# A change to a kernel

A Trainium2 kernel in raw Bass. Each change is traced through the code before it is run; then its result is given, and at the end why.

## The inputs

From the reference program:

~~~python
D_MODEL = 1024
BATCH = 1
SEQ = 2048
DEPTH = 1
DEC_BATCH = 8
DEC_SEQ = 16
PAST_LEN = 1024
CHUNK = 64
D_MIX = D_MODEL
D_A = D_MIX // 2
A_GROUPS = 4
A_GROUP_DIM = D_A // A_GROUPS
GMLP_CHUNK = 128
D_B = D_MIX - D_A
B_HEADS = 8
B_HEAD_DIM = D_B // B_HEADS
CONV_WIDTH = 4
LRU_C = 8.0
N_GROUPS = 4
EXPERTS_PER_GROUP = 8
N_EXPERTS = N_GROUPS * EXPERTS_PER_GROUP
TOP_K_INNER = 2
D_EXPERT = D_MODEL // 2
MOE_BLOCK = 128
EPS = 1e-6
kernel_name = "hymba_gmlp_rglru_hier_moe_stream_step"
~~~

The reference program's inputs, by name, type and shape:

~~~text
x_prompt: float32 [1, 2048, 1024]
x_sample: float32 [8, 16, 1024]
state_conv: float32 [1, 8, 3, 512]
state_rglru: float32 [1, 8, 512]
norm1_g: float32 [1, 1024]
w_in: float32 [1, 1024, 2048]
gmlp_ln_g: float32 [1, 512]
gmlp_ln_b: float32 [1, 512]
gmlp_w_s: float32 [1, 4, 128, 128]
gmlp_b_s: float32 [1, 4, 128]
conv_w: float32 [1, 4, 512]
conv_b: float32 [1, 512]
lru_w_a: float32 [1, 8, 64, 64]
lru_b_a: float32 [1, 8, 64]
lru_w_x: float32 [1, 8, 64, 64]
lru_b_x: float32 [1, 8, 64]
lru_lambda: float32 [1, 512]
w_out: float32 [1, 1024, 1024]
norm2_g: float32 [1, 1024]
router_group_w: float32 [1, 1024, 4]
router_group_b: float32 [1, 4]
router_expert_w: float32 [1, 1024, 32]
router_expert_b: float32 [1, 32]
expert_w_gate: float32 [1, 32, 1024, 512]
expert_w_up: float32 [1, 32, 1024, 512]
expert_w_down: float32 [1, 32, 512, 1024]
final_norm_g: float32 [1024]
~~~

## The kernel

This version passes the check below. Parts that the changes do not touch are left out, as marked.

~~~python
from contextlib import ExitStack
import concourse.bass as bass
from concourse import mybir
ALU = mybir.AluOpType
ACT = mybir.ActivationFunctionType
AX = mybir.AxisListType
F32 = mybir.dt.float32
U32 = mybir.dt.uint32
I32 = mybir.dt.int32
BF16 = mybir.dt.bfloat16
P = 128
D = 1024
KD = D // P
DA = 512
NC = DA // P
GT = 2
G = GT * P
SEQ = 2048
NPG = SEQ // G
STREAMS, FRAMES = 8, 16
NTOK = SEQ + STREAMS * FRAMES
NTILE = NTOK // P
TAPS = 4
NG, EPG = 4, 8
NE = NG * EPG
DE = 512
KE = DE // P
SIZES = (180, 156, 140, 132, 128)
CH = SIZES[0]
R1 = CH - P
RT = 64
CPE = -(-NTOK // CH)
SLOTS = CPE * CH
TMIN = 66
NW = NE + 1
EPS = 1e-6
GELU_C = 0.7978845608028654
BANKS = 8
BANK = 512
N_PAD = 96
RG = 4
LH = P // 2
DW = D + 16
FAR = 65536
class PsumJobs:
    def __init__(self, segments, begins):
        self.first, self.per, self.where = {}, {}, {}
        done = [0] * BANKS
        for name, times, jobs in segments:
            per = [0] * BANKS
            fresh = 0
            for job in jobs:
# ... lines 53 to 56 left out
                per[b] += 1
            self.first[name], self.per[name] = [d - begins.get(name, 0) * p for d, p in zip(done, per)], per
            done = [d + times * p for d, p in zip(done, per)]
    def bank(self, seg, job):
        return self.where[seg, job][0]
    def before(self, seg, it, job):
        b, u = self.where[seg, job]
        return it * self.per[seg][b] + (self.first[seg][b] + u)
def group_jobs(tiles, prev, ahead, plain=False):
    jobs = []
    for t in range(2):
        jobs += [f"xb{t}"] + ([f"lp{t - 1}"] if 0 < t <= prev else [])
        jobs += [f"h2T{t}a", f"h2T{t}b"] if t < prev else []
    jobs += (["lg0"] if prev else []) + ["v0"] + (["lp1"] if prev > 1 else [])
    jobs += [f"v{t}" for t in range(1, tiles)] + (["lg1"] if prev > 1 else [])
    jobs += [f"ga{c}" for c in range(NC)] + ["gg0", "gg1"] + (["pf"] if prev else [])
    jobs += [f"s{t}" for t in range(tiles)] + ["u0", "u1"]
    jobs += [f"xT{j}" for j in range(4)] if ahead else []
    return jobs + (["p2", "p4", "p1", "p5", "p6", "p3", "p7@p2"] if not plain
                   else [f"o{t}{h}" for t in range(tiles) for h in range(2)])
PAIRS = range(KD // 2)
JOBS = PsumJobs([
    ("start", 1, ["gb0", "gb1"] + [f"xT{j}" for j in range(4)]),
    ("first", 1, group_jobs(GT, 0, GT, True)),
    ("loop", NPG - 2, group_jobs(GT, GT, GT)),
    ("final", 1, group_jobs(GT, GT, 1)),
# ... lines 83 to 88 left out
def squares(g, what, t):
    if what == "in":
        if isinstance(g, int) and g == 0:
            return t
        return (g - 1) * 2 * GT + GT + t
    if isinstance(g, int) and g >= NPG - 1:
        return (NPG - 1) * 2 * GT + GT + 1 + (g - NPG + 1) * GT + t
    return g * 2 * GT + 2 * GT + t
def hymba_step(nc, a):
    with ExitStack() as ctx:
        def sb(name, shape, dt=F32):
            return ctx.enter_context(nc.sbuf_tensor(name, shape, dt))
        def sem(name):
            return ctx.enter_context(nc.semaphore(name))
        acc = nc.dram_tensor("acc_rows", [NTOK, DW], F32).ap()
        mixed = nc.dram_tensor("w_mixed", [3, P, 4 * BANK], F32).ap()
        h2_rows = nc.dram_tensor("h2_rows", [NTOK, D], F32).ap()
        table = nc.dram_tensor("slot_table", [NE * SLOTS + CH, 2], U32).ap()
# ... lines 107 to 141 left out
        before = sb("before", [P, P], BF16)
# ... lines 143 to 227 left out
        ps = [ctx.enter_context(nc.psum_tensor(f"ps{b}", [P, BANK], F32)) for b in range(BANKS)]
# ... lines 229 to 287 left out
        w_loaded = [[sem(f"w_loaded{i}{x}") for x in ("gu", "d")] for i in range(2)]
        ix_loaded = sem("ix_loaded")
        xg_loaded = sem("xg_loaded")
        sg_ready = sem("sg_ready")
        nx_loaded = sem("nx_loaded")
# ... lines 293 to 312 left out
        def wait(eng, s, value):
            if not (isinstance(value, int) and value <= 0):
                eng.wait_ge(s, value)
        def wait_full(eng, seg, it, job):
            eng.wait_ge(psum_full[JOBS.bank(seg, job)], JOBS.before(seg, it, job) + 1)
            return ps[JOBS.bank(seg, job)]
        def wait_free(eng, seg, it, job):
            wait(eng, psum_read[JOBS.bank(seg, job)], JOBS.before(seg, it, job))
            return ps[JOBS.bank(seg, job)]
        def wait_out(eng, seg, it, job):
            eng.wait_ge(psum_read[JOBS.bank(seg, job)], JOBS.before(seg, it, job) + 1)
        def full(seg, job):
            return psum_full[JOBS.bank(seg, job)]
        def read(seg, job):
            return psum_read[JOBS.bank(seg, job)]
        pads = iter(range(N_PAD))
        def carry(eng):
            n = next(pads)
            return eng.tensor_tensor(pad[:, n:n + 1], mhalf[:, 0:1], mhalf[:, 0:1], ALU.mult)
        N_CONST = 12
        def size_ends(eng):
            return [0] + [eng.value_load(plan[0:1, 2 * P + k:2 * P + k + 1], min_val=2 * k + 4, max_val=P - 2)
                          for k in range(len(SIZES))]
        def rest_width(size):
            return RT // 2 if size - P <= RT // 2 else RT
        block = ctx.enter_context(nc.Block())
        @block.sync
        def _(sp):
            def load_x(g, t, dst, s):
                sp.dma_start(dst[:, t], a["x"].rearrange("(n p) d -> n p d", p=P)[bass.ds(g * GT + t, 1)]
                             .rearrange("a p d -> p (a d)")).then_inc(s[t], 16)
# ... lines 344 to 347 left out
            def load_w(lo, n, s):
                sp.dma_start(w_in_v[:, :, lo:lo + n], win[:, :, lo:lo + n]).then_inc(s, 16)
# ... lines 350 to 398 left out
            def quarter(i, j):
                return a["w_out"].rearrange("(k p) n -> p k n", p=P)[:, 4 * i:4 * i + 4, j * BANK:(j + 1) * BANK]
            def load_q(s, src):
                sp.dma_start(w_q[s], src).then_inc(wo_loaded[s], 16)
            def load_mixed(s, i):
                sp.dma_start(w_flat[s], mixed[i]).then_inc(wo_loaded[s], 16)
            for s, (i, j) in ((3, (0, 0)), (2, (0, 1)), (1, (1, 0)), (0, (1, 1))):
                load_q(s, quarter(i, j))
            def keep_mixed():
                sp.wait_ge(mix_ready, 2)
                sp.dma_start(mixed[1], w_flat[2]).then_inc(wo_loaded[2], 16)
                sp.wait_ge(mix_ready, 4)
                sp.dma_start(mixed[0], w_flat[0]).then_inc(wo_loaded[0], 16)
                sp.dma_start(mixed[2], w_flat[1]).then_inc(wo_loaded[1], 16)
                sp.wait_ge(wo_loaded[2], 32)
                load_q(2, quarter(0, 0))
                sp.wait_ge(wo_loaded[0], 32)
                load_q(0, quarter(1, 0))
            def rows(dst, g, t):
                n = g * GT + t
                return dst[0:NTOK].rearrange("(n p) d -> n p d", p=P)[bass.ds(n, 1)].rearrange("a p d -> p (a d)")
            def group(seg, it, g, nxt, tiles):
                for t in range(nxt):
                    if t == 0:
                        wait_full(sp, seg, it, "xT3")
                    load_x(g + 2, t, xa, xa_loaded)
                def store_x1(t, job):
                    wait_out(sp, seg, it, job)
                    sp.dma_start(rows(acc, g, t)[:, 0:D], xr[:, t]).then_inc(acc_stored[t], 16)
                if seg in ("loop", "final"):
                    wait_full(sp, seg, it, "p2")
                    load_mixed(0, 0)
                    wait_full(sp, seg, it, "p4")
                    load_q(1, quarter(1, 1))
                    wait_full(sp, seg, it, "p1")
                    load_mixed(2, 1)
                    if seg == "final":
                        wait_full(sp, seg, it, "p5")
                        load_q(3, quarter(0, 1))
                    wait_full(sp, seg, it, "p6")
                    load_q(0, quarter(1, 0))
                    if seg != "final":
                        wait_full(sp, seg, it, "p3")
                        load_mixed(1, 2)
                    store_x1(0, "p3")
                    wait_full(sp, seg, it, "p7")
                    load_q(2, quarter(0, 0))
                    store_x1(1, "p7")
                else:
                    for t in range(tiles):
                        store_x1(t, f"o{t}1")
                for t in range(tiles):
                    sp.wait_ge(h2_ready[t], g + 1)
                    sp.dma_start(rows(h2_rows, g, t), h2[:, t]).then_inc(h2_stored[t], 16)
            def next_xr(seg, it, g, tiles):
                for t in range(tiles):
                    sp.wait_ge(h2_stored[t], 16 * g)
                    sp.wait_ge(acc_stored[t], 16 * g)
                    load_x(g, t, xr, xr_loaded)
            group("first", 0, 0, GT, GT)
            sp.dma_start(g2c[:], a["norm2_g"].rearrange("a (k p) -> p k a", p=P), allow_slow_non_contiguous=True).then_inc(g2c_loaded, 16)
            keep_mixed()
# ... lines 461 to 466 left out
            group("final", 0, NPG - 1, 0, GT)
            sp.wait_ge(halo_ready, 1 + NPG)
            sp.dma_start(a["conv_p"], xbT[:, :, 0:TAPS - 1]).then_inc(state_out, 16)
            sp.wait_ge(h_ready, NPG)
            sp.dma_start(a["h_p"], hlast[:]).then_inc(state_out, 16)
            next_xr("last", 0, NPG, 1)
            sp.wait_ge(vn_ready, GT * NPG + 1)
            sp.dma_start(a["v_s"], vn[:, 0]).then_inc(state_out, 16)
            wait_out(sp, "last", 0, "xb1")
            for c in range(NC):
                sp.dma_start(a["conv_s"][:, c], xbs[:, c, :, FRAMES:FRAMES + TAPS - 1]).then_inc(state_out, 16)
            sp.wait_ge(h_ready, NPG + 1)
            sp.dma_start(a["h_s"], h0s[:]).then_inc(state_out, 16)
            wait_full(sp, "last", 0, "u1")
            def gate_up(e, i):
                for dst, src in ((wg_e[i], a["w_gate"]), (wu_e[i], a["w_up"])):
                    sp.dma_start(dst, src.rearrange("e (k p) f -> e p k f", p=P)[bass.ds(e, 1)]
                                 .rearrange("a p k f -> p (a k) f")).then_inc(w_loaded[i][0], 16)
            def down(e, i):
                sp.dma_start(wd_e[i], a["w_down"].rearrange("e (f p) d -> e p f d", p=P)[bass.ds(e, 1)]
                             .rearrange("a p f d -> p (a f) d")).then_inc(w_loaded[i][1], 16)
            gate_up(0, 0)
            group("last", 0, NPG, 0, 1)
            down(0, 0)
            sp.wait_ge(xn_ready, GT * NPG + 1)
            sp.dma_start(g1b[:], a["final_g"].broadcast_to([P, D])).then_inc(fg_loaded, 16)
            sp.wait_ge(acc_stored[0], 16 * (NPG + 1))
            sp.wait_ge(h2_stored[0], 16 * (NPG + 1))
            wait_out(sp, "early", 0, "plan")
            chunks = sp.value_load(plan[0:1, 2 * P + len(SIZES) - 1:2 * P + len(SIZES)], min_val=2 * len(SIZES) + 2, max_val=P - 2)
            def expert(q):
                return sp.value_load(plan[0:1, bass.ds(q, 1)], min_val=0, max_val=NE - 1)
            e = expert(1)
            gate_up(e, 1)
            down(e, 1)
            e = expert(2)
            wait_full(sp, "early", 0, "lgu")
            gate_up(e, 0)
            wait_full(sp, "early", 0, "rs")
            down(e, 0)
            e = expert(3)
            wait_full(sp, "chunk", 1, f"gu{KE - 1}")
            gate_up(e, 1)
            wait_full(sp, "chunk", 1, "rs")
            down(e, 1)
            with sp.Fori(4, chunks, 2) as q:
                for i in range(2):
                    e = expert(q + i)
                    wait_full(sp, "chunk", q + i - 2, f"gu{KE - 1}")
                    gate_up(e, i)
                    wait_full(sp, "chunk", q + i - 2, "rs")
                    down(e, i)
            sp.wait_ge(state_out, 16 * (NC + 4))
            for t in range(GT):
                n = NPG + (t == 0)
                sp.wait_ge(acc_stored[t], 16 * n)
                sp.wait_ge(h2_stored[t], 16 * n)
        @block.gpsimd
        def _(pool):
            def made(ins, s=const_pool):
                ins.then_inc(s, 1)
# ... lines 528 to 549 left out
            def root(col, n):
                pool.wait_ge(sq_ready, n + 1)
                carry(pool)
                nc.gpsimd.tensor_scalar(rstd[:, col:col + 1], ssq[:, col:col + 1], 1.0 / D, EPS, ALU.mult,
                                        ALU.add).then_inc(rs_link, 1)
                pool.wait_ge(rs_link, n + 1)
                nc.gpsimd.tensor_tensor(rstd[:, col:col + 1], rstd[:, col:col + 1], mhalf[:, 0:1],
                                        ALU.pow).then_inc(rs_ready, 1)
# ... lines 558 to 574 left out
            def scatter(n, t):
                pool.wait_ge(slot_ready, n + 1)
                carry(pool)
                for k in range(2):
                    pool.indirect_dma_start(table, bass.IndirectOffsetOnAxis(ap=slot[:, t, k:k + 1], axis=0),
                                            pay[:, t, k, :], None).then_inc(scattered, 16)
            def mix():
                wait_full(pool, "first", 0, "o11")
                nc.gpsimd.tensor_tensor(w_flat[3], w_flat[2], w_flat[3], ALU.subtract).then_inc(mix_ready, 1)
                nc.gpsimd.tensor_tensor(w_flat[2], w_flat[0], w_flat[2], ALU.subtract).then_inc(mix_ready, 1)
                pool.wait_ge(mix_ready, 1)
                nc.gpsimd.tensor_tensor(w_flat[0], w_flat[0], w_flat[3], ALU.subtract).then_inc(mix_ready, 1)
                pool.wait_ge(mix_ready, 3)
                nc.gpsimd.tensor_tensor(w_flat[1], w_flat[1], w_flat[0], ALU.subtract).then_inc(mix_ready, 1)
            def gather(h, tokens=NTOK):
                n = half_rows[h]
                pool.indirect_dma_start(xg[0:n, h, :], None, h2_rows[0:tokens],
                                        bass.IndirectOffsetOnAxis(ap=idx_in[0:n, h, 0:1], axis=0),
                                        bounds_check=tokens - 1, oob_is_err=False).then_inc(xg_loaded, 16)
            def early_index():
                pool.wait_ge(scattered, 16 * 2 * GT * NPG)
                pool.dma_start(idx_in[:, 0, :], table[0:P]).then_inc(ix_loaded, 16)
            def early_rows():
                for t in range(GT):
                    pool.wait_ge(h2_stored[t], 16 * NPG)
                pool.wait_ge(q_ready, NPG + 1)
                pool.wait_ge(ix_loaded, 16)
                gather(0, SEQ)
            def group(g, tiles, prev, ahead):
                for t in range(tiles):
                    pool.wait_ge(var_ready, g * GT + t + 1)
                    carry(pool)
                    nc.gpsimd.tensor_scalar(vrs[:, t], vmv[:, t, :, 1], EPS, None, ALU.add).then_inc(vrs_link, 1)
                    pool.wait_ge(vrs_link, g * GT + t + 1)
                    nc.gpsimd.tensor_tensor(vrs[:, t], vrs[:, t], mhalf[:], ALU.pow).then_inc(vrs_ready, 1)
                for t in range(ahead):
                    root(t, squares(g + 1, "in", t))
                for t in range(prev):
                    scatter((g - 1) * GT + t, t)
                if ahead == 0:
                    early_index()
                for t in range(tiles):
                    root(GT + t, squares(g, "x1", t))
                if ahead == 0:
                    early_rows()
                if prev:
                    pool.wait_ge(scattered, 16 * 2 * GT * g)
                    pool.nop().then_inc(pay_free, 1)
# ... lines 623 to 631 left out
            def load_index_at(row, dst, s):
                pool.dma_start(dst[:, 0, :], table[bass.ds(row, P)]).then_inc(s, 16)
                pool.dma_start(dst[0:R1, 1, :], table[P:][bass.ds(row, R1)]).then_inc(s, 16)
            pool.dma_start(idx_in[0:R1, 1, :], table[P:CH]).then_inc(ix_loaded, 16)
            load_index_at(0, idx_nx, nx_loaded)
            for t in range(GT):
                pool.wait_ge(h2_stored[t], 16 * (NPG + (t == 0)))
                pool.wait_ge(acc_stored[t], 16 * (NPG + (t == 0)))
            wait_full(pool, "last", 0, "o01")
            pool.wait_ge(ix_loaded, 32)
            gather(1)
            wait_out(pool, "early", 0, "plan")
            chunks = pool.value_load(plan[0:1, 2 * P + len(SIZES) - 1:2 * P + len(SIZES)], min_val=2 * len(SIZES) + 2, max_val=P - 2)
            final_q = pool.value_load(plan[0:1, 2 * P + len(SIZES):2 * P + len(SIZES) + 1], min_val=2 * len(SIZES) + 1, max_val=P - 3)
            def load_index(q, dst, s):
                row = pool.value_load(plan[0:1, bass.ds(q + P, 1)], min_val=0, max_val=NE * SLOTS)
                load_index_at(row, dst, s)
            def carried(n):
                pool.wait_ge(moe_carry, n)
                carry(pool).then_inc(moe_carry, 1)
            def gather_rows():
                for h in range(2):
                    gather(h)
            pool.wait_ge(xg_loaded, 32)
            load_index(1, idx_in, ix_loaded)
            pool.wait_ge(ix_loaded, 64)
            wait_full(pool, "early", 0, "p3")
            wait_full(pool, "early", 0, "l1")
            gather_rows()
            load_index_at(0, idx_y, y_stored)
            pool.nop().then_inc(yrs_ready, 1)
            pool.nop().then_inc(moe_carry, 5)
            def fetch_rows():
                for h, n in enumerate(half_rows):
                    pool.indirect_dma_start(part[0:n, h, :], None, acc,
                                            bass.IndirectOffsetOnAxis(ap=idx_out[0:n, h, 0:1], axis=0),
                                            bounds_check=NTOK - 1, oob_is_err=False).then_inc(part_loaded, 16)
            def roots(n, halves=half_rows):
                pool.wait_ge(ysq_ready, 2 * n + 1 + len(halves))
                carried(7 * n + 3)
                nc.gpsimd.tensor_scalar(rstd[:, 0:2], ssq[:, 0:2], 1.0 / D, EPS, ALU.mult,
                                        ALU.add).then_inc(yms_ready, 1)
                pool.wait_ge(yms_ready, n)
                nc.gpsimd.tensor_tensor(rstd[:, 0:2], rstd[:, 0:2], mhalf[:, 0:2], ALU.pow).then_inc(yrs_ready, 1)
            def store_rows(n, c, done, halves=half_rows):
                pool.wait_ge(iy_ready, n)
                pool.wait_ge(yfin_ready, done)
                carried(c)
                for h, r in enumerate(halves):
                    pool.indirect_dma_start(a["y"], bass.IndirectOffsetOnAxis(ap=idx_y[0:r, h, 0:1], axis=0),
                                            yfin[h], None,
                                            bounds_check=NTOK - 1, oob_is_err=False).then_inc(y_stored, 16)
            def row_numbers(n):
                nc.gpsimd.tensor_copy(tok2[:, :, 0:1], idx_out[:, :, 0:1]).then_inc(tok_link, 1)
                pool.wait_ge(tok_link, n + 1)
                nc.gpsimd.tensor_tensor(tok2[:, :, 1:2], tok2[:, :, 0:1], far[:], ALU.add).then_inc(tok_ready, 1)
            def next_rows(q, c):
                pool.wait_ge(nx_loaded, 32 * q + 32)
                carried(c)
                nc.gpsimd.tensor_copy(idx_out[:], idx_nx[:]).then_inc(io_ready, 1)
                pool.wait_ge(io_ready, q + 1)
                carried(c + 1)
                fetch_rows()
                row_numbers(q)
            def more_rows(q, seg, c):
                pool.wait_ge(ix_loaded, 32 * q + 96)
                wait_full(pool, seg, q, "xT3")
                carried(c)
                gather_rows()
                load_index(q + 1, idx_nx, nx_loaded)
            def finish(q, more):
# ... lines 703 to 709 left out
                if more:
                    pool.wait_ge(xg_loaded, 32 * q + 64)
                    load_index(q + 2, idx_in, ix_loaded)
                roots(q)
                pool.wait_ge(part_stored, 32 * q)
# ... lines 715 to 720 left out
            pool.wait_ge(marks_ready, 3)
            pool.wait_ge(xg_loaded, 64)
            load_index(2, idx_in, ix_loaded)
            next_rows(0, 5)
            more_rows(0, "early", 7)
# ... lines 726 to 731 left out
            store_rows(chunks, 7 * chunks + 4, 2 * final_q + 1, half_rows[0:1])
            pool.wait_ge(xg_loaded, 32 * chunks + 32)
            pool.wait_ge(nx_loaded, 32 * chunks)
            pool.wait_ge(part_stored, 32 * final_q)
            pool.wait_ge(y_stored, 32 * chunks + 16)
        @block.tensor
        def _(pe):
            def inputs(seg, it, tiles, have):
                n = tiles * P
                pe.wait_ge(xn_ready, have)
                for j in range(4):
                    bank = wait_free(pe, seg, it, f"xT{j}")
                    for kk in range(2):
                        for t in range(tiles):
                            mm = pe.transpose(bank[:, kk * n + t * P:kk * n + (t + 1) * P],
                                              xa[:, t, (2 * j + kk) * P:(2 * j + kk + 1) * P], ident[:])
                    mm.then_inc(full(seg, f"xT{j}"), 1)
            def group(seg, it, g, tiles, prev, ahead):
                n = tiles * P
                def channels(kind, lo, p):
                    bank = wait_free(pe, seg, it, f"{kind}{p}")
                    for cc in range(2):
                        col = lo + (2 * p + cc) * P
                        for k in range(KD):
                            mm = pe.matmul(bank[:, cc * n:(cc + 1) * n], w_in_v[:, k, col:col + P], hT[:, k, 0:n],
                                           start=(k == 0), stop=(k == KD - 1))
                    mm.then_inc(full(seg, f"{kind}{p}"), 1)
                def first_use(s, count):
                    if seg == "first":
                        pe.wait_ge(s, count)
                first_use(xb_loaded, 16)
# ... lines 763 to 774 left out
                for t in range(tiles):
                    bank = wait_free(pe, seg, it, f"v{t}")
                    for k in range(KD):
                        if t == 1 and prev > 1 and k == 0:
                            halves(seg, it, 1)
                        if t == 1 and prev > 1 and k == 4:
                            fold_halves(seg, it, 1)
                        mm = pe.matmul(bank[:, :], hT[:, k, t * P:(t + 1) * P], w_in_v[:, k, DA:2 * DA],
                                       start=(k == 0), stop=(k == KD - 1))
                    mm.then_inc(full(seg, f"v{t}"), 1)
                if prev > 1 and tiles == 1:
                    halves(seg, it, 1)
                first_use(const_dma, 16 * N_CONST)
                for p in range(2):
                    banks = [wait_free(pe, seg, it, f"ga{2 * p + h}") for h in range(2)]
                    for cc in range(2):
                        c = 2 * p + cc
                        pe.wait_ge(xc_ready, NC * g + c + 1)
                        for h in range(2):
# ... lines 794 to 796 left out
                            if cc:
                                mm.then_inc(full(seg, f"ga{2 * p + h}"), 1)
                    if prev > 1 and tiles == 1 and p == 0:
                        fold_halves(seg, it, 1)
                first_use(w1_loaded[3], 16)
# ... lines 802 to 815 left out
                for p in range(2):
                    channels("u", 0, p)
                if ahead:
                    inputs(seg, it, ahead, (g + 1) * GT + ahead)
                if seg in ("loop", "final"):
                    products(seg, it, g)
                else:
                    where, counts = (((3, 2), (1, 0)), (1, 1, 1, 1)) if seg == "first" else \
                        (((2, 3), (0, 1)), (2 * NPG + 1, 2 * NPG - 1, 2 * NPG + 1, 2))
                    wait_out(pe, seg, it, "u1")
                    for x, count in enumerate(counts):
                        pe.wait_ge(wo_loaded[x], 16 * count)
                    for t in range(tiles):
                        for i in range(2):
                            if i:
                                pe.wait_ge(cat_ready, g + 1)
                            for h in range(2):
                                bank = wait_free(pe, seg, it, f"o{t}{h}")
                                for k in range(4):
                                    mm = pe.matmul(bank[:, :], catT[:, 4 * i + k, t * P:(t + 1) * P],
                                                   w_q[where[i][h]][:, k, :], start=(i == 0 and k == 0),
                                                   stop=(i == 1 and k == 3))
                                if i:
                                    mm.then_inc(full(seg, f"o{t}{h}"), 1)
                if ahead:
                    wait_out(pe, seg, it, "xT3")
            def products(seg, it, g):
                def product(job, lhs, s):
                    bank = wait_free(pe, seg, it, job)
                    for k in range(4):
                        mm = pe.matmul(bank[:, :], lhs[:, k, :], w_q[s][:, k, :], start=(k == 0), stop=(k == 3))
                    mm.then_inc(full(seg, job), 1)
# ... lines 848 to 880 left out
            def halves(seg, it, t):
                bank = wait_free(pe, seg, it, f"lp{t}")
                wait_out(pe, seg, it, f"h2T{t}b")
                for k in range(0, KD, 2):
                    for h in range(2):
                        mm = pe.matmul(bank[h * LH:(h + 1) * LH, 0:P], rw[:, k + h, :], h2T[:, k + h, :],
                                       start=(k == 0), stop=(k == KD - 2))
                mm.then_inc(full(seg, f"lp{t}"), 1)
            def fold_halves(seg, it, t):
                bank = wait_free(pe, seg, it, f"lg{t}")
                wait_out(pe, seg, it, f"lp{t}")
                pe.matmul(bank[:, 0:NG + NE], lgT[:], fold[:], start=True, stop=True).then_inc(full(seg, f"lg{t}"), 1)
            def logits(seg, it, t):
                bank = wait_free(pe, seg, it, f"lg{t}")
                wait_out(pe, seg, it, f"h2T{t}b")
                if seg == "tail":
                    pe.wait_ge(rwg_ready, 1)
                for k in range(KD):
                    mm = pe.matmul(bank[:, 0:NG + NE], h2T[:, k, :], rw[:, k, 0:NG + NE], start=(k == 0), stop=(k == KD - 1))
                mm.then_inc(full(seg, f"lg{t}"), 1)
            def count_places(seg, it, tiles, gp):
                bank = wait_free(pe, seg, it, "pf")
                n = tiles * NE
                pe.wait_ge(hot_ready, gp * GT + tiles)
                pe.matmul(bank[:, 0:n], before[:], picked[:, 0:tiles, :], start=True, stop=True)
                mm = pe.matmul(bank[:, n:2 * n], each[:], picked[:, 0:tiles, :], start=True, stop=True)
                mm.then_inc(full(seg, "pf"), 1)
            def keep_awake(n):
                for _ in range(n):
                    pe.matmul(ps[BANKS - 1][:, 0:P], ones[:, 0:P], ones[:, 0:P], start=True, stop=True)
# ... lines 911 to 920 left out
            wait_out(pe, "start", 0, "xT3")
            group("first", 0, 0, GT, 0, GT)
            pe.wait_ge(const_dve, 3)
            pe.wait_ge(fold_ready, 2)
            with pe.Fori(1, NPG - 1) as g:
                group("loop", g - 1, g, GT, GT, GT)
            group("final", 0, NPG - 1, GT, GT, 1)
            group("last", 0, NPG, 1, GT, 0)
            turn("tail", 0, 0, NPG)
            logits("tail", 0, 0)
            def columns(seg, q, n, size):
                pe.wait_ge(xg_loaded, 32 * n + 32)
                for j in PAIRS:
                    bank = wait_free(pe, seg, q, f"xT{j}")
                    for k in range(2):
                        for h, n in enumerate((P, TMIN) if size > P else (P,)):
                            at = k * (BANK // 2) + h * P
                            mm = pe.transpose(bank[:, at:at + n], xg[0:n, h, (2 * j + k) * P:(2 * j + k + 1) * P],
                                              ident[0:n, 0:n])
                    mm.then_inc(full(seg, f"xT{j}"), 1)
            def plan_rows():
                bank = wait_free(pe, "early", 0, "plan")
                pe.wait_ge(diag_ready, 1)
                for i in range(2):
                    mm = pe.matmul(bank[:, i * P:(i + 1) * P], ones[:, 0:P], diag[:, i, :], start=True, stop=True)
                mm.then_inc(full("early", "plan"), 1)
            def gate_up(seg, q, i, f, size, between=None):
                bank = wait_free(pe, seg, q, f"gu{f}")
                for m, w in enumerate((wg_e[i], wu_e[i])):
                    if m and between:
                        between()
                    for k in range(KD):
                        mm = pe.matmul(bank[:, m * CH:m * CH + size], w[:, k, f * P:(f + 1) * P],
                                       xTm[:, k, 0:size],
                                       start=(k == 0), stop=(k == KD - 1))
                mm.then_inc(full(seg, f"gu{f}"), 1)
            def rest_rows(seg, q, i, size):
                bank = wait_free(pe, seg, q, "rs")
                w = rest_width(size)
                n = D * w // P
                for f in range(KE):
                    for x in range(P // w):
                        mm = pe.matmul(bank[x * w:(x + 1) * w, 0:n], hTm[:, f, P:P + w], wd_e[i][:, f, x * n:(x + 1) * n],
                                       start=(f == 0), stop=(f == KE - 1))
                mm.then_inc(full(seg, "rs"), 1)
            def early_chunk():
                count_places("tail", 0, 1, NPG)
                pe.wait_ge(xg_loaded, 16)
                for j in PAIRS:
                    bank = wait_free(pe, "early", 0, f"p{j}")
                    for k in range(2):
                        mm = pe.transpose(bank[:, k * P:(k + 1) * P], xg[:, 0, (2 * j + k) * P:(2 * j + k + 1) * P], ident[:])
                    mm.then_inc(full("early", f"p{j}"), 1)
                pe.wait_ge(w_loaded[0][0], 32)
                wait_out(pe, "early", 0, "p3")
                for f in range(KE - 1):
                    gate_up("early", 0, 0, f, P)
                gate_up("early", 0, 0, KE - 1, P, plan_rows)
                wait_out(pe, "early", 0, f"gu{KE - 1}")
                pe.wait_ge(w_loaded[0][1], 16)
                for x in range(2):
                    rows = wait_free(pe, "early", 0, f"m{x}")
                    for f in range(KE):
                        mm = pe.matmul(rows[:, :], hTm[:, f, 0:P], wd_e[0][:, f, x * BANK:(x + 1) * BANK],
                                       start=(f == 0), stop=(f == KE - 1))
                    mm.then_inc(full("early", f"m{x}"), 1)
                pe.wait_ge(xg_loaded, 32)
                for j in range(2):
                    bank = wait_free(pe, "early", 0, f"l{j}")
                    for k in range(4):
                        kk = 4 * j + k
                        mm = pe.transpose(bank[:, k * TMIN:(k + 1) * TMIN], xg[0:TMIN, 1, kk * P:(kk + 1) * P],
                                          ident[0:TMIN, 0:TMIN])
                    mm.then_inc(full("early", f"l{j}"), 1)
                bank = wait_free(pe, "early", 0, "lgu")
                wait_out(pe, "early", 0, "l0")
                wait_out(pe, "early", 0, "l1")
                for k in range(KD):
                    for m, w in enumerate((wg_e[0], wu_e[0])):
                        mm = pe.matmul(bank[m * RT:(m + 1) * RT, :], xTm[:, k, P:P + RT], w[:, k, :],
                                       start=(k == 0), stop=(k == KD - 1))
# ... lines 1002 to 1014 left out
            def chunk(q, i, size):
                pe.wait_ge(w_loaded[i][0], 16 * (q - i) + 32)
                for f in range(KE):
                    gate_up("chunk", q, i, f, size)
                columns("chunk", q, q + 1, size)
                wait_out(pe, "chunk", q, f"gu{KE - 1}")
                pe.wait_ge(w_loaded[i][1], 8 * (q - i) + 16)
                def token_rows(job, lo, n):
                    bank = wait_free(pe, "chunk", q, job)
                    for f in range(KE):
                        mm = pe.matmul(bank[:, 0:n], hTm[:, f, 0:P], wd_e[i][:, f, lo:lo + n],
                                       start=(f == 0), stop=(f == KE - 1))
                    mm.then_inc(full("chunk", job), 1)
# ... lines 1028 to 1041 left out
        def _(act):
            def h2_columns(seg, it, t, gp, sq_n):
                if seg != "tail":
                    act.wait_ge(sq_ready, sq_n)
                for i, half in enumerate("ab"):
                    bank = wait_full(act, seg, it, f"h2T{t}{half}")
                    nc.scalar.copy(h2T[:, 4 * i:4 * i + 4, :], bank[:, :].rearrange("p (k n) -> p k n", k=4))\
                        .then_inc(read(seg, f"h2T{t}{half}"), 1)
            def halves(seg, it, t):
                bank = wait_full(act, seg, it, f"lp{t}")
                nc.scalar.copy(lgT[:], bank[:, 0:P]).then_inc(read(seg, f"lp{t}"), 1)
            def router_exp(t, gp):
                act.wait_ge(dv_ready, gp * GT + t + 1)
                nc.scalar.activation(dv[:, t, 0:NG + 1], dv[:, t, 0:NG + 1], ACT.Exp).then_inc(dve_exp, 1)
            def square(src, col, n, junk=h2T[:].rearrange("p a b -> p (a b)")):
                wait(act, sq_ready, n)
                nc.scalar.activation(junk, src, ACT.Square,
                                     accum_out=ssq[:, col:col + 1]).then_inc(sq_ready, 1)
            def input_columns(seg, it, tiles):
                n = tiles * P
                for j in range(4):
                    bank = wait_full(act, seg, it, f"xT{j}")
                    nc.scalar.copy(hT[:, 2 * j:2 * j + 2, 0:n], bank[:, 0:2 * n].rearrange("p (k n) -> p k n", k=2))\
                        .then_inc(read(seg, f"xT{j}"), 1)
            def group(seg, it, g, tiles, prev, ahead):
                n = tiles * P
                act.wait_ge(halo_ready, g + 1)
# ... lines 1069 to 1085 left out
                def next_squares():
                    for t in range(ahead):
                        act.wait_ge(xa_loaded[t], 16 * g + 32)
                        square(xa[:, t], t, squares(g + 1, "in", t))
                if seg != "first":
                    next_squares()
                for j in range(NC):
# ... lines 1093 to 1100 left out
                    ins.then_inc(read(seg, f"ga{j}"), 1)
                if seg == "first":
                    next_squares()
                    act.wait_ge(table_ready, 16 * 6)
# ... lines 1105 to 1122 left out
                nc.scalar.activation(gt[:, :, 0:n], gt[:, :, 0:n], ACT.Tanh, scale=GELU_C).then_inc(gth_ready, 1)
                if ahead:
                    input_columns(seg, it, ahead)
                if seg == "last":
                    return
# ... lines 1128 to 1141 left out
            nc.scalar.activation(lamt[:, 2], lamt[:, 1], ACT.Ln, bias=ones[:, 0:1]).then_inc(act_link, 1)
            group("first", 0, 0, GT, 0, GT)
            with act.Fori(1, NPG - 1) as g:
                group("loop", g - 1, g, GT, GT, GT)
# ... lines 1146 to 1152 left out
            def x_columns(seg, q, size):
                for j in PAIRS:
                    bank = wait_full(act, seg, q, f"xT{j}")
                    nc.scalar.copy(xTm[:, 2 * j:2 * j + 2, 0:size], bank[:, :].rearrange("p (x n) -> p x n", x=2)[:, :, 0:size])\
                        .then_inc(read(seg, f"xT{j}"), 1)
            def row_squares(n, halves=half_rows):
                for h, r in enumerate(halves):
                    act.wait_ge(added, 2 * n + 1 + h)
                    act.wait_ge(ysq_ready, 2 * n + 1 + h)
                    act.wait_ge(yrs_ready, n)
                    nc.scalar.activation(junk[0:r], ysb[0:r, h, 0:D], ACT.Square, accum_out=ssq[0:r, h:h + 1])\
                        .then_inc(ysq_ready, 1)
            def chunk(q, size):
                for f in range(KE):
                    if f == KE - 1:
                        row_squares(q)
                    bank = wait_full(act, "chunk", q, f"gu{f}")
                    nc.scalar.activation(sg[:, f, 0:size], bank[:, 0:size], ACT.Silu).then_inc(sg_ready, 1)
                x_columns("chunk", q, size)
                act.wait_ge(part_stored, 32 * q)
                act.wait_ge(yfin_ready, 2 * q)
                for x in range(2):
                    token_rows("chunk", q, x, BANK // 2 if x and size == P else BANK)
            def token_rows(seg, q, x, n):
                bank = wait_full(act, seg, q, f"m{x}")
                nc.scalar.copy(ysb[:, 0, x * BANK:x * BANK + n], bank[:, 0:n]).then_inc(read(seg, f"m{x}"), 1)
# ... lines 1179 to 1207 left out
        def _(dve):
            V = nc.vector
            def linked(s):
                state = [0, 0]
                def start(base):
                    state[0], state[1] = base, 0
                def link(ins):
                    state[1] += 1
                    ins.then_inc(s, 1)
                    dve.wait_ge(s, state[0] + state[1])
                return start, link, state
# ... lines 1219 to 1221 left out
            start_p, plink, plan_n = linked(dve_plan)
            def input_rows(g, tiles):
                for t in range(tiles):
                    dve.wait_ge(rs_ready, squares(g, "in", t) + 1)
                    V.scalar_tensor_tensor(out=xa[:, t], in0=xa[:, t], scalar=rstd[:, t:t + 1], in1=g1b[:],
                                           op0=ALU.mult, op1=ALU.mult).then_inc(xn_ready, 1)
# ... lines 1228 to 1254 left out
            MAIN, CHOOSE, ASSIGN = 22, 13, 9
            def group(seg, it, g, tiles, prev, ahead):
# ... lines 1257 to 1276 left out
                if prev > 0:
                    choose(seg, it, 0, g - 1)
                if seg == "first":
                    dve.wait_ge(const_dma, 16 * N_CONST)
                for t in range(tiles):
                    bank = wait_full(dve, seg, it, f"v{t}")
                    for c in range(NC):
                        ins = V.bn_stats(vst[:, t, c, :], bank[:, c * P:(c + 1) * P])
                    link(ins)
                    carry(dve)
                    for c in range(NC):
                        ins = V.bn_aggr(vmv[:, t, c, :], vst[:, t, c, :])
                    ins.then_inc(var_ready, 1)
                    dve.wait_ge(vrs_ready, g * GT + t + 1)
                    for c in range(NC):
                        ins = V.tensor_scalar(vn[:, t, c * P:(c + 1) * P], bank[:, c * P:(c + 1) * P],
                                              vmv[:, t, c, 0:1], vrs[:, t, c:c + 1], ALU.subtract, ALU.mult)
                    ins.then_inc(read(seg, f"v{t}"), 1)
                    if t == 0 and prev > 1:
                        choose(seg, it, 1, g - 1)
                    wait_out(dve, seg, it, f"v{t}")
                    link(V.tensor_tensor(vn[:, t], vn[:, t], lngb[:], ALU.mult))
                    V.tensor_tensor(vn[:, t], vn[:, t], lnbb[:], ALU.add).then_inc(vn_ready, 1)
                wait_out(dve, seg, it, f"ga{NC - 1}")
                if seg == "first":
                    dve.wait_ge(table_ready, 16 * 6)
                iv, rv, av, qv = ri[:, 1, :, 0:n], ri[:, 0, :, 0:n], aT[:, :, 0:n], qT[:, :, 0:n]
                link(V.tensor_tensor(iv, iv, xcT[:, :, 0:n], ALU.mult))
                dve.wait_ge(at_ready, NC * g + NC)
                link(V.tensor_tensor(qv, av, av, ALU.mult))
                V.scalar_tensor_tensor(out=qv, in0=qv, scalar=1.0, in1=rv, op0=ALU.add, op1=ALU.mult).then_inc(q_ready, 1)
                def spatial_sums():
                    for t in range(tiles):
                        bank = wait_full(dve, seg, it, f"s{t}")
                        if seg == "last":
                            for c in range(NC):
                                ins = V.tensor_tensor(
                                    sS[:, c, 0:n].rearrange("p (s f) -> p s f", f=FRAMES),
                                    bank[:, c * P:(c + 1) * P].rearrange("p (s f) -> p s f", f=FRAMES),
                                    bsb[:, c:c + 1, 0:FRAMES].broadcast_to([P, STREAMS, FRAMES]), ALU.add)
                        else:
                            ins = V.tensor_tensor(sS[:, :, t * P:(t + 1) * P], bank[:, :].rearrange("p (c n) -> p c n", c=NC),
                                                  bsb[:], ALU.add)
                        ins.then_inc(read(seg, f"s{t}"), 1)
                        wait_out(dve, seg, it, f"s{t}")
                if seg == "last":
                    spatial_sums()
                dve.wait_ge(gain_ready, g + 1)
                link(V.tensor_tensor(iv, iv, qv, ALU.mult))
                if seg == "last":
                    at_first, b_first = (x[:, :, 0:P:FRAMES] for x in (aT, ri[:, 1]))
                    link(V.tensor_tensor(h0s[:], at_first, h0s[:], ALU.mult))
# ... lines 1329 to 1341 left out
                def mixer_a():
                    for p in range(2):
                        bank = wait_full(dve, seg, it, f"u{p}")
                        V.tensor_tensor(catT[:, 2 * p:2 * p + 2, 0:n], bank[:, 0:2 * n].rearrange("p (c n) -> p c n", c=2),
                                        sS[:, 2 * p:2 * p + 2, 0:n], ALU.mult).then_inc(read(seg, f"u{p}"), 1)
                if seg == "last":
                    for t in range(prev):
                        dve.wait_ge(h2_stored[t], 16 * g)
                    mixer_a()
                wait_out(dve, seg, it, "gg1")
                gv, tv = gS[:, :, 0:n], gt[:, :, 0:n]
                link(V.tensor_scalar(tv, tv, 0.044715, 1.0, ALU.mult, ALU.add))
                V.tensor_tensor(tv, tv, gv, ALU.mult).then_inc(gin_ready, 1)
                if prev:
                    take_places(seg, it, prev)
                if seg != "last":
                    spatial_sums()
                dve.wait_ge(gth_ready, g + 1)
                link(V.scalar_tensor_tensor(out=tv, in0=tv, scalar=1.0, in1=gv, op0=ALU.add, op1=ALU.mult))
                for t in range(prev):
                    dve.wait_ge(h2_stored[t], 16 * g)
                V.scalar_tensor_tensor(out=catT[:, NC:, 0:n], in0=tv, scalar=0.5, in1=qv, op0=ALU.mult,
                                       op1=ALU.mult).then_inc(cat_ready, 1)
                if seg == "first":
                    dve.wait_ge(g1_loaded, 16)
                input_rows(g + 1, ahead)
                if seg != "last":
                    mixer_a()
                if seg in ("loop", "final"):
                    a1, a2 = catT[:, 0:4], catT[:, 4:8]
                    wait_out(dve, seg, it, "u1")
                    dve.wait_ge(cat_ready, g + 1)
                    V.tensor_tensor(sums[:, 0], a1[:, :, P:], a2[:, :, P:], ALU.add).then_inc(sum_ready, 1)
                    V.tensor_tensor(a1[:, :, P:], a1[:, :, 0:P], a1[:, :, P:], ALU.subtract).then_inc(sum_ready, 1)
                    dve.wait_ge(sum_ready, 4 * g - 3)
                    V.tensor_tensor(sums[:, 1], sums[:, 0], a1[:, :, 0:P], ALU.subtract).then_inc(sum_ready, 1)
                if prev:
                    assign(seg, it, prev, g - 1)
                if seg in ("loop", "final"):
                    dve.wait_ge(sum_ready, 4 * g - 1)
                    wait_full(dve, seg, it, "p2")
                    V.tensor_tensor(a2[:, :, 0:P], a2[:, :, 0:P], sums[:, 1], ALU.subtract).then_inc(sum_ready, 1)
                if seg == "last":
                    dve.wait_ge(g2c_loaded, 16)
                    wait_full(dve, seg, it, "lg1")
                    V.tensor_tensor(rw[:], rw[:], g2c[:].broadcast_to([P, KD, LH]),
                                    ALU.mult).then_inc(rwg_ready, 1)
                for t in range(tiles):
                    dve.wait_ge(xr_loaded[t], 16 * g + 16)
                def add(job, t, h):
                    bank = wait_full(dve, seg, it, job)
                    x = xr[:, t, h * BANK:(h + 1) * BANK]
                    return V.tensor_tensor(x, bank[:, :], x, ALU.add)
# ... lines 1395 to 1422 left out
                for t in range(tiles):
                    dve.wait_ge(rs_ready, squares(g, "x1", t) + 1)
                    V.scalar_tensor_tensor(out=h2[:, t], in0=xr[:, t], scalar=rstd[:, GT + t:GT + t + 1], in1=g2b[:],
                                           op0=ALU.mult, op1=ALU.mult).then_inc(h2_ready[t], 1)
                if seg == "first":
                    assert main[1] == MAIN, main[1]
            def choose(seg, it, t, gp):
# ... lines 1430 to 1463 left out
            def take_places(seg, it, tiles):
                bank = wait_full(dve, seg, it, "pf")
                V.tensor_copy(places[:, 0:64 * tiles], bank[:, 0:64 * tiles]).then_inc(read(seg, "pf"), 1)
            def assign(seg, it, tiles, gp):
                bank = places
                wait_out(dve, seg, it, "pf")
                for t in range(tiles):
# ... lines 1471 to 1491 left out
                    assert assign_n[1] == ASSIGN, assign_n[1]
            group("first", 0, 0, GT, 0, GT)
            dve.wait_ge(const_pool, 9)
            with dve.Fori(1, NPG - 1) as g:
# ... lines 1496 to 1503 left out
            def gated(seg, q, f, size):
                bank = ps[JOBS.bank(seg, f"gu{f}")]
                dve.wait_ge(sg_ready, KE * q + f + 1)
                V.tensor_tensor(hTm[:, f, 0:size], bank[:, CH:CH + size], sg[:, f, 0:size], ALU.mult)\
                    .then_inc(read(seg, f"gu{f}"), 1)
# ... lines 1509 to 1564 left out
            V.tensor_copy(plan[0:1, 0:2 * P], bank[0:1, 0:2 * P]).then_inc(read("early", "plan"), 1)
# ... lines 1566 to 1581 left out
            def norm_rows(n, halves=half_rows):
                dve.wait_ge(y_stored, 32 * n)
                dve.wait_ge(oy_ready, n)
                V.tensor_copy(idx_y[:, :, 0:1], offy[:]).then_inc(iy_ready, 1)
                dve.wait_ge(yrs_ready, n + 1)
                for h, r in enumerate(halves):
                    V.scalar_tensor_tensor(out=yfin[h], in0=ysb[0:r, h, 0:D], scalar=rstd[0:r, h:h + 1],
                                           in1=g1b[0:r], op0=ALU.mult, op1=ALU.mult).then_inc(yfin_ready, 1)
# ... lines 1590 to 1603 left out
            def rest_rows(seg, q, size):
                bank = wait_full(dve, seg, q, "rs")
                w = rest_width(size)
                n = D * w // P
                for x in range(P // w):
                    ins = V.tensor_copy(ysb[0:size - P, 1, x * n:(x + 1) * n], bank[x * w:x * w + size - P, 0:n])
                ins.then_inc(read(seg, "rs"), 1)
            def early_chunk():
                bank = wait_full(dve, "early", 0, "lgu")
                dve.wait_ge(sgl_ready, 1)
                V.tensor_tensor(hrow[0:RT], bank[RT:, :], sgl, ALU.mult).then_inc(read("early", "lgu"), 1)
                bank = wait_full(dve, "early", 0, "lh")
                V.tensor_copy(hTm[:, :, P:CH], bank[:, 0:KE * TMIN].rearrange("p (f n) -> p f n", f=KE)[:, :, 0:R1])\
                    .then_inc(read("early", "lh"), 1)
                rest_rows("early", 0, CH)
                wait_out(dve, "early", 0, "rs")
# ... lines 1620 to 1630 left out
def kernel(**inputs):
# ... lines 1632 to 1656 left out
    aps = {n: nc.dram_tensor(f"in_{n}", v.shape, F32, kind="ExternalInput").ap() for n, v in arrays.items()}
    aps |= {n: nc.dram_tensor(f"out_{n}", v, F32, kind="ExternalOutput").ap() for n, v in outs.items()}
# ... lines 1659 to 1667 left out
~~~

## The check

Each version is built for the chip and then run in the instruction-level simulator with its race detector on. The run must end, and the outputs must be finite and agree with the reference within bounds. A version can fail by a data race, a semaphore race, a deadlock, NaN or inf, wrong values, a read of memory that it has not written, or a refusal by the build. The simulator fills memory that was never written with NaN and refuses most reads of bytes that still belong to an earlier tile. The race detector takes semaphore waits and drains, with what follows from them, as order. Queue order serves between TensorE's matmuls and transposes, except in the row-tile case below; on another engine it does not order a compute instruction's write after an earlier compute instruction's read, whatever the distance. It also counts as data races, when nothing orders them, two engines on one PSUM bank and 32-partition quadrant, reads included; two matmuls from different row tiles of one tiling mode into one bank and quadrant; and two Pool instructions in which different Q7 cores both read or both write the same 16 partitions, the cores being counted from each operand's start partition. A wait on an engine's compute instruction covers its earlier compute instructions. Most reads of SBUF or PSUM bytes last written under another tensor's name are refused, padding included.

## Change 1, to the kernel above

~~~diff
--- before.py
+++ after.py
@@ -487,6 +487,7 @@
                              .rearrange("a p f d -> p (a f) d")).then_inc(w_loaded[i][1], 16)
             gate_up(0, 0)
             group("last", 0, NPG, 0, 1)
+            sp.wait_ge(xg_loaded, 16)
             down(0, 0)
             sp.wait_ge(xn_ready, GT * NPG + 1)
             sp.dma_start(g1b[:], a["final_g"].broadcast_to([P, D])).then_inc(fg_loaded, 16)
@@ -497,7 +498,9 @@
             def expert(q):
                 return sp.value_load(plan[0:1, bass.ds(q, 1)], min_val=0, max_val=NE - 1)
             e = expert(1)
+            sp.wait_ge(ix_loaded, 64)
             gate_up(e, 1)
+            sp.wait_ge(xg_loaded, 64)
             down(e, 1)
             e = expert(2)
             wait_full(sp, "early", 0, "lgu")
@@ -656,8 +659,9 @@
             load_index(1, idx_in, ix_loaded)
             pool.wait_ge(ix_loaded, 64)
             wait_full(pool, "early", 0, "p3")
+            gather(0)
             wait_full(pool, "early", 0, "l1")
-            gather_rows()
+            gather(1)
             load_index_at(0, idx_y, y_stored)
             pool.nop().then_inc(yrs_ready, 1)
             pool.nop().then_inc(moe_carry, 5)
@@ -944,11 +948,9 @@
                 for i in range(2):
                     mm = pe.matmul(bank[:, i * P:(i + 1) * P], ones[:, 0:P], diag[:, i, :], start=True, stop=True)
                 mm.then_inc(full("early", "plan"), 1)
-            def gate_up(seg, q, i, f, size, between=None):
+            def gate_up(seg, q, i, f, size):
                 bank = wait_free(pe, seg, q, f"gu{f}")
                 for m, w in enumerate((wg_e[i], wu_e[i])):
-                    if m and between:
-                        between()
                     for k in range(KD):
                         mm = pe.matmul(bank[:, m * CH:m * CH + size], w[:, k, f * P:(f + 1) * P],
                                        xTm[:, k, 0:size],
@@ -973,9 +975,10 @@
                     mm.then_inc(full("early", f"p{j}"), 1)
                 pe.wait_ge(w_loaded[0][0], 32)
                 wait_out(pe, "early", 0, "p3")
-                for f in range(KE - 1):
+                for f in range(KE):
+                    if f == KE - 1:
+                        plan_rows()
                     gate_up("early", 0, 0, f, P)
-                gate_up("early", 0, 0, KE - 1, P, plan_rows)
                 wait_out(pe, "early", 0, f"gu{KE - 1}")
                 pe.wait_ge(w_loaded[0][1], 16)
                 for x in range(2):
@@ -1302,6 +1305,8 @@
                     dve.wait_ge(table_ready, 16 * 6)
                 iv, rv, av, qv = ri[:, 1, :, 0:n], ri[:, 0, :, 0:n], aT[:, :, 0:n], qT[:, :, 0:n]
                 link(V.tensor_tensor(iv, iv, xcT[:, :, 0:n], ALU.mult))
+                if seg != "first":
+                    input_rows(g + 1, ahead)
                 dve.wait_ge(at_ready, NC * g + NC)
                 link(V.tensor_tensor(qv, av, av, ALU.mult))
                 V.scalar_tensor_tensor(out=qv, in0=qv, scalar=1.0, in1=rv, op0=ALU.add, op1=ALU.mult).then_inc(q_ready, 1)
@@ -1364,7 +1369,7 @@
                                        op1=ALU.mult).then_inc(cat_ready, 1)
                 if seg == "first":
                     dve.wait_ge(g1_loaded, 16)
-                input_rows(g + 1, ahead)
+                    input_rows(g + 1, ahead)
                 if seg != "last":
                     mixer_a()
                 if seg in ("loop", "final"):
~~~

### Trace

1. The diff, in order.
   - SP: `sp.wait_ge(xg_loaded, 16)` added before `down(0, 0)`.
   - SP: `sp.wait_ge(ix_loaded, 64)` before `gate_up(e, 1)` and `sp.wait_ge(xg_loaded, 64)` before `down(e, 1)`, for expert 1.
   - Pool: `gather_rows()` split. `gather(0)` is now issued after `p3` and before the wait on `l1`, `gather(1)` after it. Touches `xg[:, 0]`, `idx_in`, `xg_loaded`.
   - PE: `gate_up` loses `between`. In `early_chunk`, `plan_rows()` moves from between the two halves of `gu3` to before `gu3`.
   - DVE: `input_rows(g + 1, ahead)` stays in its old place only for `first`. In the other segments it runs after the product on `iv` and before `dve.wait_ge(at_ready, ...)`. Touches `xa`, `rstd`, `g1b`, `rs_ready`, `xn_ready`.

2. SP wait on `xg_loaded` 16. The first increment is `gather(0, SEQ)` in `early_rows`, in the Pool's group with `ahead == 0`. Does it depend on anything SP issues after the new wait? It needs `h2_stored[t] >= 16 * NPG` (128), from stores of groups 0 to 7, all issued. It also needs `q_ready >= 9`, which DVE raises before its `gain_ready` wait, and `ix_loaded >= 16`, from the Pool's own load. Before it stand the x1 roots of the last group, and SP itself has passed `h2_ready[0] >= 9` in `group("last", ...)`, which already follows those roots. `down(0, 0)` and the `final_g` load feed none of these, so there is no cycle.

3. Can that 16 be met by mixed increments? The next increment is `gather(1)`, issued after `o01` and `ix_loaded` 32 but with no wait on `xg_loaded`; whether both gathers may be in flight is left open here. The Trainium skill's DMA page warns that two DMAs sharing one semaphore can fill each other's count. The new wait guards only the weight load into `wd_e[0]`, which reads no gathered byte, so an early pass harms no data there. The semaphore side has a direct counterpart: PE's `pe.wait_ge(xg_loaded, 16)` in `early_chunk` stands against the same two DMAs, both issued from the Pool queue, and PE does read the rows. The new wait adds another waiter on the same threshold with the same two producers. The exposure is therefore not new, though it is not excluded from the page alone.

4. SP wait on `ix_loaded` 64. Values: `early_index` 16, `table[P:CH]` 32, `load_index(1, idx_in, ...)` 48 and 64. The next raise is `load_index(2, ...)`, after the Pool's `xg_loaded` 64, which itself follows its `ix_loaded` 64. No later increment can help meet 64. Reaching 64 requires `xg_loaded` 32, `plan` read, and SP's stores up to the last group, all issued. SP has already waited for `plan`. No part needs `w_loaded[1]`.

5. SP wait on `xg_loaded` 64. It needs `gather(0)` and `gather(1)` of chunk 1, hence `p3` and `l1` full. On PE, `l1` comes after `w_loaded[0][0]` 32 (`gate_up(0, 0)`, issued), `w_loaded[0][1]` 16 (`down(0, 0)`, issued once step 2's wait passes) and `xg_loaded` 32. `down(e, 1)` feeds `w_loaded[1][1]`, which PE waits for in `chunk(1, 1, ...)`. `lgu` and `rs`, awaited by SP afterwards for expert 2, use `wg_e[0]`, `wu_e[0]` and `wd_e[0]`. Parts of `early_chunk` are left out, but the printed prefix up to `l1` needs nothing from slot 1. The following gathers are in `more_rows(0, "early", 7)`, after the Pool's own wait for 64, so the count is unambiguous.

6. Pool `gather(0)` before `l1`. Does it overwrite `xg[:, 0]` under a reader? The early readers are the four `p{j}` transposes, `PAIRS` being 0 to 3. Each reads `xg[:, 0, ...]`, and the increment on `p3` is on the last transpose. TensorE matmuls complete in program order, by the Trainium skill's page on that engine, so `wait_full(pool, "early", 0, "p3")` covers all of them. The `l0` and `l1` transposes read `xg[0:TMIN, 1, ...]`, a different slice, and `gather(1)` still waits for `l1`.

7. Index and source of that gather. `idx_in[0:128, 0, 0:1]` is loaded by `load_index(1)`, closed by `pool.wait_ge(ix_loaded, 64)`. Overwriting `idx_in` then followed `xg_loaded` 32, so the old gathers had finished reading it. The source `h2_rows` over `NTOK` rows is complete by the waits on `h2_stored` 144 and 128.

8. Count seen by PE. Could an early 48 falsify PE's waits for 16 or 32? `gather(0)` is issued only after the Pool has seen 32, so neither threshold is met by it prematurely. `columns` with n = 1 waits for 64, the sum of both new gathers. Whether another name shares the bytes of `xg[:, 0]` between `p3` and `l1` lies in the omitted allocations; the printed reads show none.

9. PE `plan_rows`. Formerly: `wait_free` on `gu3`, gate half, plan matmuls, up half, increment on `gu3`. Now: plan matmuls, then all of `gu3`. The increments were already in the order `plan`, then `gu3`, and remain so. Could `plan` and `gu3` share a bank, so that `before` now disagrees with issue order? The segment's list is omitted, but in the old form one of the two `wait_free` calls, on `gu3` or on `plan`, would then have waited for a read that could not yet come. They are therefore different banks, and per-bank counts do not change. `diag_ready` was required before `gu3` could be full, so its producer cannot have depended on `gu3`. Printed callers of `gate_up` in `chunk` pass no `between`.

10. DVE `input_rows` in the loop: deadlock? For g = 1 it waits `rs_ready` at `squares(2, "in", t) + 1`, that is 7 and 8. For g = 6 it waits 27 and 28. For `final`, `ahead` is 1 and the value is 31. ACT outside `first` runs `next_squares()` before its `ga` loop, and DVE has just passed `wait_out(dve, seg, it, "ga3")`, so those squares are issued ahead of a read already completed. The Pool's part is `root(t, squares(g + 1, "in", t))`, preceded in the group only by the variance work, whose `var_ready` DVE has already raised and whose `vrs_ready` DVE has already seen. `scatter`, which needs `slot_ready`, comes after these roots. No wait points back at the blocked DVE.

11. Data of the moved rows. `xa[:, t]` is read by the square, which precedes `rs_ready` through `sq_ready`, and ACT waited `xa_loaded[t]` at `16 * g + 32` first. The old reader of `xa`, the `xT` transposes, preceded that load through SP's `wait_full` on `xT3`. The next load follows `xT3` of this group, which follows `xn_ready` at `(g + 1) * GT + ahead`. In the groups, `rstd[:, t]` is rewritten only after squares of newly loaded rows, hence after the same chain. `g1b` was waited for in `first`, and is overwritten only after `xn_ready` 17, the `final` increment.

12. Links and counts on DVE. `input_rows` uses no `link`, so `MAIN` stays 22. The product on `iv` before it is linked; `qv` touches other buffers. In `first` the call is inside the `if`, once; elsewhere it is made once in the new place; in `last` `ahead` is 0. `xn_ready` gets the same total.

13. Weighing. No printed line yields a cycle, an unordered access or a changed value. The riskiest new access is the early `gather(0)` write to `xg[:, 0]`, closed by `wait_full(pool, "early", 0, "p3")`. The remaining doubts are the shared-semaphore wait for 16 of step 3 and unseen aliases. The forecast is that the version passes.

Verdict before the run: it passes the check (chance of passing: 88 in 100).

### Result

The version passed the check.

## Why change 1 passed

A near version failed with a semaphore race:

~~~text
SemaphoreRace: SP (I-325) waits for semaphore $189 xg_loaded >= 48, which can be met by Pool (I-746) (incremented it to 48) and also by Pool (I-750) (incremented it to 64): on hardware the wait may pass after either.
~~~

From that version to this one:

~~~diff
--- before.py
+++ after.py
@@ -501,5 +501,5 @@
             sp.wait_ge(ix_loaded, 64)
             gate_up(e, 1)
-            sp.wait_ge(xg_loaded, 48)
+            sp.wait_ge(xg_loaded, 64)
             down(e, 1)
             e = expert(2)
~~~

The easiest place to break was SP's wait before `down(e, 1)`. By its own `pool.wait_ge(xg_loaded, 32)` the Pool has seen 32. It then issues `gather(0)`, bringing the count to 48, and `gather(1)`, bringing it to 64. Between them stands only `wait_full(pool, "early", 0, "l1")`, which does not depend on the first gather's completion.

The near version waited there for 48. The message says that threshold can be met by the increment to 48 and also by the one to 64. The Trainium skill's DMA page gives the mechanism: each DMA's engines finish independently, so two DMAs in flight on one semaphore can fill each other's count.

The passing version waits for 64, the full sum of both gathers. The next gathers, in `more_rows(0, "early", 7)`, come after the Pool's own `pool.wait_ge(xg_loaded, 64)`, so no later increment can help meet it. The rule comes from the message and that page.

The wait closes no cycle in the printed lines: of the expert weights, `p3` and `l1` need none beyond those of slot 0, whose loads SP issued earlier. The early write to `xg[:, 0]` follows all four `p{j}` transposes, and `l0` and `l1` read `xg[0:TMIN, 1, ...]`. The moved `input_rows` waits for roots that the Pool reaches before any wait on the blocked DVE work.

On a chip. No chip run of this version is shown, and a pass in the simulator leaves that open.

The trace in hindsight. The forecast was right. Step 5 decided it: the count for 64 is unambiguous because the following gathers stand behind the Pool's own wait for 64. Step 3 says `gather(1)` is issued "with no wait on `xg_loaded`"; Pool lines between the last group and the index loads are left out, so that rests on unseen text. The pass settles, for the checker, that the wait for 16 is not ambiguous; the order likely comes from the Pool's wait for `ix_loaded` 32 before `gather(1)`, raised by a DMA that the Pool issued after `gather(0, SEQ)`, while between the two gathers at 48 and 64 it waits for no later DMA. Step 9 inferred separate banks for `plan` and `gu3` without the job list, and step 8 left aliases of `xg[:, 0]` open; the run raised no fault on either. Recounted: 7 and 8, 27 and 28, 31, and `xn_ready` 17 all hold.

To carry over. When a wait is added on a DMA semaphore, list the DMAs that can be in flight at once: every increment that the threshold does not count must be ordered after the added wait or after the increments that it counts; here that made the threshold the full sum of both gathers.
